# A change to a kernel

A Trainium2 kernel in raw Bass. Each change is traced through the code before it is run; then its result is given, and at the end why.

## The inputs

From the reference program:

~~~python
D_MODEL = 1024
BATCH = 1
SEQ = 256
DEPTH = 1
GRID_W = 64
CTX_LEN = 256
D_MIX = D_MODEL
CONV_CH = D_MIX // 2
CONV_WIDTH = 31
N_HEADS = 8
HEAD_DIM = (D_MIX - CONV_CH) // N_HEADS
ATTN_W = N_HEADS * HEAD_DIM
NA_ROWS = 8
NA_COLS = 16
QB_W = 16
KB_W = 32
N_EXPERTS = 16
D_EXPERT = 2048
EC_FACTOR = 2
N_MOD = 6
EPS = 1e-6
NEG_INF = -1e30
W_IN_COLS = 2 * CONV_CH + 3 * ATTN_W
DEPTH_2 = 2
CHUNK = 64
Q_BLOCK = 128
N_A_LAYERS = DEPTH_2 // 2
N_B_LAYERS = DEPTH_2 - N_A_LAYERS
NEG = -1e30
A_HEADS = 16
A_HEAD_DIM = D_MODEL // A_HEADS
IDX_HEADS = 8
IDX_DIM = 64
TOPK_MAX = 256
A_IN_COLS = A_HEADS * A_HEAD_DIM + 2 * A_HEAD_DIM + IDX_HEADS * IDX_DIM + IDX_DIM + IDX_HEADS
N_BUCKETS = 32
MAX_DISTANCE = 128
B_HEADS = 16
QK_NOPE = 64
QK_ROPE = 32
QK_DIM = QK_NOPE + QK_ROPE
V_DIM = 64
KV_LORA = 256
Q_LORA = 384
ROPE_THETA = 10000.0
D_FF = 4 * D_MODEL
_drawn_inputs = setup_inputs
def setup_inputs(seed=0):
    out = dict(first_inputs(seed))
    for name, value in second_inputs(seed + 1).items():
        if name != "x":
            out[name + "_2"] = value
    return out
def setup_inputs(seed=0):
    import zlib
    import numpy as np
    out = dict(_drawn_inputs(seed))
    spreads = {}
    factors = {'norm_mix_g': 3.491,
     'conv_b': 2.843,
     'conv_ln_g': 3.9,
     'conv_ln_b': 3.824,
     'rpb': 5.154,
     'norm_ffn_g': 2.805,
     'a_q_norm_2': 8.0,
     'a_k_norm_2': 8.0,
     'kv_norm_2': 8.0,
     'kv_lora_norm_2': 8.0,
     'k_norm_2': 8.0,
     'b_attn_norm_2': 8.0,
     'b_q_lora_norm_2': 8.0,
     'b_q_norm_2': 8.0}
    for name, (base, spread) in spreads.items():
        noise = np.random.default_rng([zlib.crc32(name.encode()), seed]).standard_normal(out[name].shape)
        drawn = base * np.exp(spread * noise) if base else spread * noise
        out[name] = jnp.asarray(drawn.astype(out[name].dtype))
    for name, factor in factors.items():
        out[name] = (out[name] * factor).astype(out[name].dtype)
    return out
~~~

## The kernel

This version passes the check below. Parts that the changes do not touch are left out, as marked.

~~~python
from contextlib import ExitStack
import numpy as np
import concourse.bass as bass
from concourse import mybir
F32 = mybir.dt.float32
F32R = mybir.dt.float32r
ALU = mybir.AluOpType
ACT = mybir.ActivationFunctionType
AX = mybir.AxisListType.X
P = 128
T = 256
NT = T // P
D = 1024
KD = D // P
# ... lines 15 to 17 left out
GRID_W = 64
# ... lines 19 to 23 left out
HD = 64
RPB_R, RPB_C = 2 * NA_ROWS - 1, 2 * NA_COLS - 1
L_CTX = 256
N_EXP = 16
D_EXP = 2048
CAP = 2 * T // N_EXP
CHUNK = 64
HEADS = 16
# ... lines 32 to 36 left out
REL = 2 * T - 1
QK_NOPE, QK_ROPE, QK_DIM = 64, 32, 96
KV_LORA, Q_LORA = 256, 384
D_FF = 4 * D
# ... lines 41 to 43 left out
FC = 512
N_FC = D_FF // FC
C_ID, C_TRI, C_ONE, C_IOTA, C_COL, C_CHK, C_COS, C_SIN, C_REV, C_CHR, C_END = (
    0, 128, 256, 384, 416, 480, 608, 672, 736, 864, 992)
V_C, V_CC, V_MIX, V_FFN, V_A, V_KV, V_B, V_MLP = 0, 8, 16, 24, 32, 40, 48, 56
V_CB, V_LG, V_LB, V_KVL, V_QL, V_AQ, V_AK, V_KN, V_QN, V_END = 72, 76, 80, 84, 86, 89, 90, 91, 92, 93
# ... lines 50 to 62 left out
    pos = np.arange(T, dtype=np.float32)
# ... lines 64 to 79 left out
class Banks:
    def __init__(self, full, free, chunk_used):
        self.full, self.free, self.chunk_used = full, free, chunk_used
        self.fills, self.signals, self.at, self.last, self.marks = [0] * 8, [0] * 8, {}, 7, {}
    def add(self, name, chunk=None, among=range(8)):
# ... lines 85 to 87 left out
        self.last = b
# ... lines 89 to 91 left out
    def mark(self, name):
        self.marks[name] = list(self.fills)
    def bank(self, name):
        return self.at[name][0]
    def filled(self, name):
        b, _, n, chunk = self.at[name]
        return (self.full[b], n) if chunk is None else (self.chunk_used, chunk + 1)
    def fill_sem(self, name):
        return self.full[self.at[name][0]]
    def drain_sem(self, name):
        return self.free[self.at[name][0]]
    def wait_free(self, eng, name):
# ... lines 104 to 112 stand in the diff
        self.eng, self.sem, self.n, self.turn = eng, sem, 0, 0
    def __call__(self, ins):
        ins.then_inc(self.sem, 1)
        self.n += 1
        self.eng.wait_ge(self.sem, self.turn + self.n)
# ... lines 118 to 121 left out
def two_blocks(nc, I, out, rel_scratch):
    ctx = ExitStack()
    with ctx:
        def sb(name, shape, dtype=F32, scope=ctx):
            return scope.enter_context(nc.sbuf_tensor(name, shape, dtype))
        sems = {}
        def sem(name):
            if name not in sems:
                sems[name] = ctx.enter_context(nc.semaphore(name))
            return sems[name]
        REGIONS = {"ring": [SLOTS, SLOT], "xn": [NT, D], "feat": [4096], "big": [6144], "mid": [4096], "low": [4096],
# ... lines 133 to 136 left out
        con = sb("con", [P, C_END])
# ... lines 138 to 144 left out
        A2 = sb("A2", [P, KD])
        B2 = sb("B2", [P, KD])
# ... lines 147 to 154 stand in the diff
            v = region[:, at:at + n]
            if len(shape) == 2:
                v = v.rearrange("p (a b) -> p a b", a=shape[0])
            if len(shape) == 3:
                v = v.rearrange("p (a b c) -> p a b c", a=shape[0], b=shape[1])
            return v
        taken = [0]
        def stat(n):
            taken[0] += n
# ... lines 164 to 175 stand in the diff
        vpad = cut(big, 4096, 4, T + 2 * PAD)
# ... lines 177 to 186 left out
        tmp = prob[:, 0:512]
        G, Gw, gfin = cut(big, 0, NT, 512), cut(big, 1024, NT, 512), cut(big, 2048, D)
        xsT, sgx, hid, hidT, ysb = (cut(mid, 0, KD, CAP), mid[:, 256:768], mid[:, 768:1280], cut(mid, 1280, 4, P),
                                    mid[:, 1792:2304])
        S4, gst = mid[:, 2304:2560], cut(mid, 2560, NT, 4, CAP)
        affT, work16 = mid[0:N_EXP, 2816:3072], mid[0:N_EXP, 3072:3328]
# ... lines 193 to 196 left out
        hA2 = parts(feat_r, 0, KD, T)
        strips = cut(big, 0, HEADS, 384)
# ... lines 199 to 204 left out
        hkv, hb = parts(feat_r, 0, KD, T), parts(mid_r, 0, KD, T)
        ckr, dq = cut(xnf, 0, NT, KV_LORA + QK_ROPE), cut(xnf, 576, NT, Q_LORA)
# ... lines 207 to 231 left out
        FIRST_EXP = len(chunks)
        PER_EXP = 12
        chunks += [None] * (PER_EXP * N_EXP)
        FIRST_SPLIT = len(chunks)
        A_CUTS = [(1024, 1536), (1536, A_COLS), (0, 512), (512, 1024)]
        pa_c = [chunk(cols(I["a_w_in_2"][0], a, b)) for a, b in A_CUTS]
# ... lines 238 to 241 left out
        ukv_c = chunk(cols(I["w_ukv_2"], 0, HEADS * 2 * HD))
# ... lines 243 to 246 left out
        def mlp_chunk(layer, c, down):
            return first_mlp[layer] + (2 * c + 2 - (c == N_FC - 1) if down else max(2 * c - 1, 0))
# ... lines 249 to 274 left out
        chunk_used = sem("chunk_used")
        banks = Banks([sem(f"bank_full{b}") for b in range(8)], [sem(f"bank_free{b}") for b in range(8)], chunk_used)
        def group(*names, chunk=None, among=range(8)):
            for i, name in enumerate(names):
                banks.add(name, chunk if i == len(names) - 1 else None, among)
# ... lines 280 to 284 left out
        banks.last = 5
# ... lines 286 to 292 left out
        def attention_groups(pre, n):
            group(f"{pre}S0", f"{pre}S1")
            for i in range(n + 1):
# ... lines 296 to 299 left out
                if i:
                    group(f"{pre}O{i - 1}")
        N_AT = 16
# ... lines 303 to 311 stand in the diff
        for i in range(2, 4):
            group(f"pa{i}0", f"pa{i}1", chunk=pa_c[i])
        group(*(f"q2T{i}" for i in range(4)))
        attention_groups("sa", N_AT)
        for n in range(2):
# ... lines 317 to 323 stand in the diff
        group(*(f"ukv{t}{n}" for t in range(NT) for n in range(4)), chunk=ukv_c)
# ... lines 325 to 336 left out
            return 1, T, (first, first + 2)
# ... lines 338 to 344 stand in the diff
        def local_step(i):
# ... lines 346 to 362 left out
        def drained(name):
            b, n, _, _ = banks.at[name]
            return banks.free[b], n + 1
        def bk(name):
            return bank[banks.bank(name)]
        GATE, UP, MISC, TURN = bank[0], bank[1], bank[2], bank[3]
        SUM = bank[4:8]
        def mvec(m, who, k):
# ... lines 371 to 376 stand in the diff
        lg_m, lg_s, lg_r = stat(NT), stat(NT), stat(NT)
        hs = [stat(NT * HEADS) for _ in range(3)]
# ... lines 379 to 383 left out
        def _(sp):
# ... lines 385 to 408 left out
            def stream_mlp(layer):
# ... lines 410 to 415 left out
                stream_split(mlp_chunk(layer, N_FC - 1, True), mlp_src(layer, N_FC - 1, True))
            stream_mlp(0)
# ... lines 418 to 426 stand in the diff
            for v, g in ((V_KN, I["k_norm_2"].rearrange("(a d) -> a d", a=1)), (V_QN, I["b_q_norm_2"])):
                pool.dma_start(v_rows[v:v + 1, 0:QK_DIM], g).then_inc(sem("ld_gains"), 16)
                pool.dma_start(v_rows[v:v + 1, QK_DIM:P], g[:, 0:P - QK_DIM]).then_inc(sem("ld_gains"), 16)
            pool.wait_ge(chunk_used, 4)
            rpb = I["rpb"]
            for qr in range(T // GRID_W):
                for h in range(NA_HEADS):
# ... lines 434 to 436 left out
                    dst = bias[p0:p0 + GRID_W, qr // 2, h, :].rearrange("p (r c) -> p r c", c=GRID_W)
                    pool.dma_start(dst, src).then_inc(sem("ld_bias"), 16)
# ... lines 439 to 448 stand in the diff
                pool.tensor_tensor(low_part(n, width), loaded(n, width), high(n, width).bitcast(F32), ALU.subtract)\
                    .then_inc(sem("w_low"), 1)
            def weights_low_mlp(layer):
# ... lines 452 to 454 left out
                with pool.Fori(0, (N_FC - 2) // 3) as b:
# ... lines 456 to 463 stand in the diff
                pool.wait_ge(sem("selected"), t + 1)
                b = strips[:, :, 0:n] if t else bias0
                pool.tensor_tensor(b, strips[:, :, P * (1 - t):P * (1 - t) + n],
                                   selm[:, t, 0:n].unsqueeze(1).to_broadcast([P, HEADS, n]), ALU.add).then_inc(sem("sa_bias"), 1)
# ... lines 468 to 476 left out
        def _(act):
# ... lines 478 to 503 left out
# ... lines 504 to 515 stand in the diff
            act.wait_ge(*drained("vT"))
            act.wait_ge(sem("sc_zero"), 1)
            act.activation(sc[:, :, 0:2].rearrange("p k w -> p w k"),
                           vT[:, 0:2 * KD].rearrange("p (w k) -> p w k", w=2), ACT.Silu).then_inc(sem("silu_c"), 1)
# ... lines 520 to 522 left out
            act.dma_start(rel_scratch, rel_rows[0:HEADS, :]).then_inc(sem("rel_saved"), 16)
# ... lines 524 to 539 left out
            act.wait_ge(sem("rel_saved"), 16)
# ... lines 541 to 579 left out
            def weights_high(n, b=0):
                width = width_of(n)
                full, count = landed(n)
                act.wait_ge(full, b * (16 * 6 // RAW) + count)
                act.wait_ge(chunk_used, b * 6 + (n - RAW + 1))
                act.activation(high(n, width), loaded(n, width), ACT.Copy).then_inc(sem("w_high"), 1)
            def parts_high(name, dst, n=4, v=None):
                for i in range(n):
                    act.wait_ge(*banks.filled(f"{name}{i}"))
                    if v is None:
                        last = act.activation(dst[0][:, 2 * i:2 * i + 2, :],
                                              bk(f"{name}{i}")[:, :].rearrange("p (a b) -> p a b", a=2), ACT.Copy)
                    else:
                        for k in (2 * i, 2 * i + 1):
                            last = act.activation(dst[0][:, k, :], bk(f"{name}{i}")[:, (k % 2) * T:(k % 2 + 1) * T], ACT.Copy,
                                                  scale=vT[:, v + k:v + k + 1])
                    last.then_inc(sem("hi_out"), 1)
            def mlp_units(layer):
# ... lines 598 to 610 left out
                with act.Fori(0, (N_FC - 2) // 3) as b:
                    for i in range(3):
                        n = mlp_chunk(layer, 2 + i, False)
# ... lines 614 to 621 stand in the diff
                                      accum_out=lg_s[:, t:t + 1])
            last.then_inc(banks.drain_sem("lg"), 1)
# ... lines 624 to 639 stand in the diff
                act.activation(pa[:, 1, a:b], bk(f"pa{i}1")[:, 0:b - a], ACT.Copy).then_inc(banks.drain_sem(f"pa{i}1"), 1)
            def head_rms(name, n, scale, count):
                act.wait_ge(sem(name + "_ss"), count)
                act.activation(hs[1][:, 0:n], hs[0][:, 0:n], ACT.Sqrt, bias=eps, scale=scale)\
                    .then_inc(sem(name + "_root"), 1)
# ... lines 645 to 655 left out
            for i in (2, 3):
                project_out(i)
                head_rms("qk", 16, 1.0 / HD, i)
# ... lines 659 to 683 stand in the diff
            rms("rkv", ckr, cut(prob, 0, NT, KV_LORA), KV_LORA)
            rms("rq", dq, cut(prob, 512, NT, Q_LORA), Q_LORA)
            ss_kr = norms["rkr"][0]
            for t in range(NT):
                last = act.activation(cut(prob, 1300, NT, QK_ROPE)[:, t, :], ckr[:, t, KV_LORA:], ACT.Square,
                                      accum_out=ss_kr[:, t:t + 1])
# ... lines 690 to 696 left out
                last.then_inc(sem("hi_out"), 1)
# ... lines 698 to 717 left out
            def heads_out(name, dst, v, pairs):
                for i in pairs:
                    act.wait_ge(*banks.filled(f"{name}{i}"))
                    act.activation(dst[0:QK_DIM, 2 * i:2 * i + 2, :],
                                   bk(f"{name}{i}")[0:QK_DIM, :].rearrange("p (a b) -> p a b", a=2), ACT.Copy,
                                   scale=vT[0:QK_DIM, v:v + 1]).then_inc(banks.drain_sem(f"{name}{i}"), 1)
            heads_out("k3T", kT3, V_KN, range(8))
# ... lines 725 to 736 stand in the diff
            def need(n, turn=0):
                pe.wait_ge(slot_full[n % SLOTS], 16 * (n // SLOTS + 1) + turn)
            def used(ins):
# ... lines 740 to 753 stand in the diff
                    last = pe.matmul(bk(name)[:, 0:width], hT[:, k, n0:n0 + P], w[:, k, 0:width],
# ... lines 755 to 797 left out
            for m in range(4):
                last = pe.transpose(bk("cw")[:, m * P:m * P + TAPS], cw_rows[0:TAPS, m * P:(m + 1) * P],
# ... lines 800 to 809 stand in the diff
# ... lines 810 to 882 left out
            for n, c in enumerate(wo1):
# ... lines 884 to 891 stand in the diff
# ... lines 892 to 907 left out
            pe.wait_ge(*drained("mkT"))
            banks.wait_free(pe, "pos")
# ... lines 910 to 919 stand in the diff
                    for t in range(NT):
                        last = pe.matmul(MISC[:, k * CAP:(k + 1) * CAP], xn[:, t, k * P:(k + 1) * P],
                                         G[:, t, bass.ds(e * CAP, CAP)], start=(t == 0), stop=(t == NT - 1),
                                         skip_group_check=True)
# ... lines 924 to 955 left out
                pe.wait_ge(sem("ex_y"), e + 1)
                for t in range(NT):
# ... lines 958 to 966 stand in the diff
                need_split(pa_c[i])
# ... lines 968 to 1028 left out
            def mlp(layer):
                n0 = 2 * N_FC * layer
                def up(c, turn=0, turn_n=0):
                    n = mlp_chunk(layer, c, False)
                    need_split(n, turn_n)
                    for m in range(4):
                        if m % 2 == 0 and n0 + 2 * c + m // 2 > 1:
                            pe.wait_ge(sem("ml_relu"), n0 + 2 * c + m // 2 - 1 + turn)
                        for k in range(KD):
                            last = split_product(bank[m // 2][:, (m % 2) * T:(m % 2 + 1) * T],
                                                 [w[:, k, m * P:(m + 1) * P] for w in split_as(n, KD, FC)],
                                                 [h[:, k, :] for h in hA2], k == 0, k == KD - 1)
                        if m == 1:
                            last.then_inc(sem("ml_up"), 1)
                    used(last)
                def down(c, turn=0, turn_n=0):
                    n = mlp_chunk(layer, c, True)
                    need_split(n, turn_n)
                    pe.wait_ge(sem("ml_unit"), n0 + 2 * c + 2 + turn)
                    for t in range(NT):
                        for d in range(2):
                            for kk in range(4):
# ... lines 1051 to 1056 stand in the diff
                down(0)
                with pe.Fori(0, (N_FC - 2) // 3) as b:
                    for i in range(3):
# ... lines 1060 to 1074 stand in the diff
            pe.wait_ge(sem("lat_n"), 1)
# ... lines 1076 to 1116 left out
            attend("la", pair_step, la_scores, la_outputs)
# ... lines 1118 to 1125 stand in the diff
        @block.vector
        def _(dve):
# ... lines 1128 to 1140 stand in the diff
            def parts_low(name, dst, n=4, v=None):
                for i in range(n):
                    dve.wait_ge(*hi_out(f"{name}{i}"))
# ... lines 1144 to 1150 left out
            def plain(name, dst, n):
                for i in range(n):
                    dve.wait_ge(*banks.filled(f"{name}{i}"))
                    dve.tensor_copy(dst[:, 2 * i:2 * i + 2, :], split(bk(f"{name}{i}")[:, :], 2))\
# ... lines 1155 to 1161 stand in the diff
            dve.wait_ge(*drained("vT"))
# ... lines 1163 to 1170 stand in the diff
                dve.tensor_tensor(modrow[:, r, :], bk(f"mod{r}")[:, :], brow[:, r, :], ALU.add)\
# ... lines 1172 to 1225 left out
                last = dve.tensor_copy(B2[:, 4 * j:4 * j + 4], modT[:, n // 4, :, n % 4, 0])
# ... lines 1227 to 1235 stand in the diff
            link(last)
# ... lines 1237 to 1282 left out
            for n in range(2):
                for t in range(NT):
                    dve.wait_ge(*banks.filled(f"wo{t}{n}"))
                    dve.tensor_tensor(tmp, bk(f"wo{t}{n}")[:, :], g1bc[:, 512 * n:512 * n + 512], ALU.mult)\
                        .then_inc(banks.drain_sem(f"wo{t}{n}"), 1)
# ... lines 1288 to 1297 stand in the diff
                    last = dve.tensor_scalar(hA[:, k, :], bk(f"x2T{i}")[:, (k % 2) * T:(k % 2 + 1) * T],
                                             A2[:, k:k + 1], B2[:, k:k + 1], ALU.mult, ALU.add)
                last.then_inc(banks.drain_sem(f"x2T{i}"), 1)
            dve.wait_ge(*banks.filled("lg"))
            dve.tensor_reduce(lg_m, split(bk("lg")[:, 0:NT * N_EXP], NT), AX, ALU.max, negate=True).then_inc(sem("lg_max"), 1)
# ... lines 1303 to 1312 left out
            dve.tensor_copy(affT, bk("affT")[0:N_EXP, 0:T]).then_inc(banks.drain_sem("affT"), 1)
# ... lines 1314 to 1317 left out
            dve.tensor_copy(mk, split(bk("mkT")[:, 0:NT * N_EXP], NT)).then_inc(banks.drain_sem("mkT"), 1)
            dve.wait_ge(*drained("mkT"))
            dve.wait_ge(*banks.filled("pos"))
            dve.tensor_tensor(posm, split(bk("pos")[:, 0:NT * N_EXP], NT), mk, ALU.mult).then_inc(banks.drain_sem("pos"), 1)
# ... lines 1322 to 1332 left out
            with dve.Fori(0, N_EXP) as e:
# ... lines 1334 to 1341 left out
                dve.tensor_copy(S4, TURN[:, 0:T]).then_inc(sem("ex_scat"), 1)
                dve.wait_ge(sem("ex_silu"), e + 1)
                dve.wait_ge(chunk_used, e * PER_EXP + FIRST_EXP + 8)
# ... lines 1345 to 1370 stand in the diff
                dve.wait_ge(*banks.filled(f"pa{i}0"))
# ... lines 1372 to 1429 left out
            def sa_bias(i, s):
                t, n, _ = tile_step(i)
                dve.wait_ge(sem("sa_bias"), t + 1)
# ... lines 1433 to 1450 stand in the diff
                        dve.wait_ge(sem("ml_relu"), 2 * blocks + (2 * N_FC * layer + 2 * c + half + 1))
                        r = relu_sb[half]
                        hi, lo = (u[:, 2 * half:2 * half + 2, :].rearrange("p a b -> p (a b)") for u in uT[c % 3])
                        link(dve.tensor_tensor(r, r, r, ALU.mult))
                        link(dve.tensor_copy(hi, r))
                        dve.tensor_tensor(lo, r, hi.bitcast(F32), ALU.subtract).then_inc(sem("ml_unit"), 1)
                units(0)
                units(1)
                n_links = link.n
                with dve.Fori(0, (N_FC - 2) // 3) as b:
                    for i in range(3):
                        link.turn = 12 * b
# ... lines 1463 to 1491 stand in the diff
                    last = lo_part(dst, k0 + k, bk(name)[:, k * T:(k + 1) * T], v)
# ... lines 1493 to 1555 left out
            def la_mask(i, s):
# ... lines 1557 to 1564 stand in the diff
# ... lines 1565 to 1580 left out
    scratch = nc.dram_tensor("rel_scratch", (HEADS, REL), F32, kind="Internal").ap()
# ... lines 1582 to 1584 left out
~~~

## The check

Each version is built for the chip and then run in the instruction-level simulator with its race detector on. The run must end, and the outputs must be finite and agree with the reference within bounds. A version can fail by a data race, a semaphore race, a deadlock, NaN or inf, wrong values, a read of memory that it has not written, or a refusal by the build. The simulator fills memory that was never written with NaN and refuses most reads of bytes that still belong to an earlier tile. The race detector takes semaphore waits and drains, with what follows from them, as order. Queue order serves between TensorE's matmuls and transposes, except in the row-tile case below; on another engine it does not order a compute instruction's write after an earlier compute instruction's read, whatever the distance. It also counts as data races, when nothing orders them, two engines on one PSUM bank and 32-partition quadrant, reads included; two matmuls from different row tiles of one tiling mode into one bank and quadrant; and two Pool instructions in which different Q7 cores both read or both write the same 16 partitions, the cores being counted from each operand's start partition. A wait on an engine's compute instruction covers its earlier compute instructions. Most reads of SBUF or PSUM bytes last written under another tensor's name are refused, padding included.

## Change 1, to the kernel above

~~~diff
--- before.py
+++ after.py
@@ -104,9 +104,9 @@
         b, n, _, _ = self.at[name]
         if n:
             eng.wait_ge(self.free[b], n)
-    def wait_all_free(self, eng, mark):
+    def wait_all_free(self, eng, mark, among=range(8)):
         for b, n in enumerate(self.marks[mark]):
-            if n:
+            if n and b in among:
                 eng.wait_ge(self.free[b], n)
 class Link:
     def __init__(self, eng, sem):
@@ -147,8 +147,7 @@
         wr = sb("wr", [P, KD, N_EXP])
         kn_bc = sb("kn_bc", [P, QK_ROPE])
         qn_bc = sb("qn_bc", [P, QK_ROPE])
-        st = sb("st", [P, 461])
-        zero = sb("zero", [1, P])
+        st = sb("st", [P, 466])
         bank = [ctx.enter_context(nc.psum_tensor(f"bank{b}", [P, 512], F32)) for b in range(8)]
         def cut(region, at, *shape):
             n = int(np.prod(shape))
@@ -164,12 +163,12 @@
             return st[:, taken[0] - n:taken[0]]
         ident, tri, ones, reverse, chkmask_r = (con[:, c:c + P] for c in (C_ID, C_TRI, C_ONE, C_REV, C_CHR))
         iota, colmask, chkmask = con[:, C_IOTA:C_IOTA + CAP], con[:, C_COL:C_COL + GRID_W], con[:, C_CHK:C_CHK + P]
-        eps = stat(1)
+        eps, warm = stat(1), stat(1)
         ctxt = cut(low, 0, NT, D)
         sg = cut(low, 2048, 4, T)
         acc = cut(low, 3072, 4, T)
         ytm = cut(low, 2048, NT, CONV_CH)
-        g1bc, g2bc = cut(low, 0, D), cut(low, 1024, D)
+        g1bc, g2y = cut(low, 0, D), low[:, 1024:1536]
         hx = cut(feat, 0, KD, 512)
         mixT = cut(feat, 0, KD, T)
         bias = cut(big, 0, NT, NA_HEADS, T)
@@ -303,9 +302,10 @@
         attention_groups("na", N_AT)
         for n in range(2):
             group(f"wo0{n}", f"wo1{n}", chunk=wo1[n])
-        group(*(f"x2T{i}" for i in range(4)), "lg", "affT", "mkT", "pos")
+        banks.mark("sums")
+        group(*(f"x2T{i}" for i in range(4)), "lg", "affT", "mkT", "pos", among=range(4))
         banks.mark("experts")
-        group(*(f"hT{i}" for i in range(4)))
+        group(*(f"hT{i}" for i in range(4)), among=range(6))
         for i in range(2):
             group(f"pa{i}0", f"pa{i}1", chunk=pa_c[i])
         group("qiT0", "qiT1", "wi", "kkT", "ix0", "ix1", "ix2", "ix3", "ix4", "ix5")
@@ -317,7 +317,7 @@
             group(f"ao0{n}", f"ao1{n}", chunk=wo2[n])
         group(*(f"m0T{i}" for i in range(4)))
         banks.mark("mlp0")
-        group(*(f"bT{i}" for i in range(4)))
+        group(*(f"bT{i}" for i in range(4)), among=range(6))
         group("ckr0", "ckr1", chunk=dkv_c)
         group("dq0", "dq1", chunk=dq_c)
         group("ckvT", "dqT0", "dqT1")
@@ -338,7 +338,7 @@
         def sparse_heads(i):
             first = 4 * (i % 8 // 2) + i % 2
             return slice(first, first + 3, 2)
-        in_parts = [f"{g}{i}" for g, n in (("hT", 4), ("m0T", 4), ("bT", 4)) for i in range(n)]
+        in_parts = [f"{g}{i}" for g, n in (("hT", 4), ("m0T", 4), ("bT", 4), ("bTq", 4)) for i in range(n)]
         in_parts += ["ckvT", "dqT0", "dqT1"] + [f"m1T{i}" for i in range(4)]
         def hi_out(name):
             return sem("hi_out"), in_parts.index(name) + 1
@@ -371,6 +371,7 @@
             n = 2 * m + k // 4
             return modT[:, n // 4, k % 4, n % 4, who:who + 1]
         norms = {n: tuple(stat(NT) for _ in range(3)) for n in ("rx", "rc", "r2", "rf", "ra", "rm0", "rb", "rm1", "rkv", "rq", "rkr")}
+        half_ss = stat(NT * 2).rearrange("p (t d) -> p t d", t=NT)
         ln_st, ln_mv, ln_sd, ln_r = stat(2 * 6), stat(2 * 2), stat(2), stat(2)
         top8 = stat(8)
         aff, mk, posm = (stat(NT * N_EXP).rearrange("p (t e) -> p t e", t=NT) for _ in range(3))
@@ -418,9 +419,10 @@
             for n in range(first_mlp[0] + 2 * N_FC, first_mlp[1]):
                 stream_split(n, chunks[n])
             stream_mlp(1)
-            sp.wait_ge(sem("x_out"), 1)
-            sp.dma_start(out[0].rearrange("(t p) d -> p t d", p=P), x[:, :, :]).then_inc(sem("st_out"), 16)
-            sp.wait_ge(sem("st_out"), 16)
+            for t in range(NT):
+                sp.wait_ge(sem("x_out"), t + 1)
+                sp.dma_start(out[0, t * P:(t + 1) * P, :], x[:, t, :]).then_inc(sem("st_out"), 16)
+            sp.wait_ge(sem("st_out"), 16 * NT)
         @block.gpsimd
         def _(pool):
             pool.memset(brow[:, :, :], 0.0).then_inc(sem("brow_zero"), 1)
@@ -439,10 +441,6 @@
             pool.wait_ge(sem("x1"), 1)
             gf = I["norm_final_g"].rearrange("(a d) -> a d", a=1)
             pool.dma_start(gfin, gf.to_broadcast([P, D])).then_inc(sem("ld_gfin"), 16)
-            pool.wait_ge(sem("xf"), 1)
-            pool.wait_ge(sem("rel_saved"), 16)
-            pool.dma_start(strips, bass.AP(rel_scratch.tensor, 0, [[1, P], [REL, HEADS], [1, 384]]))\
-                .then_inc(sem("ld_strips"), 16)
             def weights_low(n, turn=0):
                 width = width_of(n)
                 pool.wait_ge(sem("w_high"), n - FIRST_SPLIT + 1 + turn)
@@ -456,8 +454,14 @@
                     for i in range(6):
                         weights_low(n + 3 + i, 6 * b)
                 weights_low(n + 2 * N_FC - 1)
-            for n in pa_c:
-                weights_low(n)
+            weights_low(pa_c[0])
+            weights_low(pa_c[1])
+            pool.wait_ge(sem("xf"), NT)
+            pool.wait_ge(sem("rel_saved"), 16)
+            pool.dma_start(strips, bass.AP(rel_scratch.tensor, 0, [[1, P], [REL, HEADS], [1, 384]]))\
+                .then_inc(sem("ld_strips"), 16)
+            weights_low(pa_c[2])
+            weights_low(pa_c[3])
             pool.wait_ge(sem("ld_strips"), 16)
             for t in range(NT):
                 n = P * (t + 1)
@@ -504,12 +508,18 @@
             act.dma_start(wr[:, :, :], I["w_router"][0].rearrange("(k p) e -> p k e", p=P)).then_inc(sem("ld_wr"), 16)
             for dst, src in ((kn_bc, I["k_norm_2"].rearrange("(a d) -> a d", a=1)), (qn_bc, I["b_q_norm_2"])):
                 act.dma_start(dst[:, :], src[:, QK_NOPE:].to_broadcast([P, QK_ROPE])).then_inc(sem("ld_kn"), 16)
-            def rms(name, src, junk, width):
+            def warm_root():
+                link(act.activation(warm, eps, ACT.Sqrt))
+            def rms(name, src, junk, width, ready=None):
                 ss, rs, _ = norms[name]
                 for t in range(NT):
-                    last = act.activation(junk[:, t, 0:width], src[:, t, 0:width], ACT.Square, accum_out=ss[:, t:t + 1])
-                link(last)
-                act.activation(rs, ss, ACT.Sqrt, bias=eps, scale=1.0 / width).then_inc(sem(name + "_root"), 1)
+                    for w in ready(t) if ready else ():
+                        act.wait_ge(*w)
+                    link(act.activation(junk[:, t, 0:width], src[:, t, 0:width], ACT.Square, accum_out=ss[:, t:t + 1]))
+                    act.activation(rs[:, t:t + 1], ss[:, t:t + 1], ACT.Sqrt, bias=eps, scale=1.0 / width)\
+                        .then_inc(sem(name + "_root"), 1)
+            def residual_done(name):
+                return lambda t: [drained(f"{name}{t}{n}") for n in range(2)]
             act.wait_ge(sem("eps"), 1)
             act.wait_ge(sem("ld_x"), 16)
             rms("rx", x, xn, D)
@@ -614,8 +624,8 @@
                         weights_high(n + 1, b)
                         weights_high(n + 2, b)
                         units(2 + i, 3 * b)
-            act.wait_ge(sem("x1"), 1)
-            rms("r2", x, xn, D)
+            warm_root()
+            rms("r2", x, xn, D, lambda t: [(sem("x1"), t + 1)])
             act.wait_ge(sem("lg_max"), 1)
             for t in range(NT):
                 last = act.activation(aff[:, t, :], bk("lg")[:, t * N_EXP:(t + 1) * N_EXP], ACT.Exp, bias=lg_m[:, t:t + 1],
@@ -624,16 +634,22 @@
             with act.Fori(0, N_EXP) as e:
                 act.wait_ge(chunk_used, e * PER_EXP + FIRST_EXP + 4)
                 act.activation(sgx, GATE[:, :], ACT.Silu).then_inc(sem("ex_silu"), 1)
-                act.wait_ge(chunk_used, e * PER_EXP + FIRST_EXP + 12)
-                act.activation(ysb, TURN[:, :], ACT.Copy).then_inc(sem("ex_y"), 1)
+            warm_root()
             weights_high(pa_c[0])
             weights_high(pa_c[1])
-            act.wait_ge(sem("x2"), 1)
-            rms("rf", x, xn, D)
-            act.wait_ge(sem("xf"), 1)
-            rms("ra", x, xn, D)
+            ss, rs, _ = norms["rf"]
+            for t in range(NT):
+                act.wait_ge(sem("ex_sum"), NT * (N_EXP - 1) + t + 1)
+                for d in range(2):
+                    last = act.activation(xn[:, t, 512 * d:512 * d + 512], SUM[2 * t + d][:, :], ACT.Square,
+                                          accum_out=half_ss[:, t, d:d + 1])
+                last.then_inc(sem("rf_halves"), 1)
+            for t in range(NT):
+                act.wait_ge(sem("rf_ss"), t + 1)
+                act.activation(rs[:, t:t + 1], ss[:, t:t + 1], ACT.Sqrt, bias=eps, scale=1.0 / D).then_inc(sem("rf_root"), 1)
+            rms("ra", x, xn, D, lambda t: [(sem("xf"), t + 1)])
+            parts_high("hT", hA2, v=V_A)
             weights_high(pa_c[2])
-            parts_high("hT", hA2, v=V_A)
             def project_out(i):
                 a, b = A_CUTS[i]
                 act.wait_ge(*banks.filled(f"pa{i}1"))
@@ -659,25 +675,25 @@
                 weights_high(pa_c[i] + RAW)
             attend("sa", tile_step, lambda i: sa_out(i, 0), lambda i: sem("sa_hi"))
             weights_high(wo2[0] + RAW)
-            for n in range(2):
-                for t in range(NT):
-                    act.wait_ge(*drained(f"ao{t}{n}"))
-            rms("rm0", x, xn, D)
+            warm_root()
+            rms("rm0", x, xn, D, residual_done("ao"))
+            parts_high("m0T", hA2, v=V_MLP)
             weights_high(wo2[1] + RAW)
-            parts_high("m0T", hA2, v=V_MLP)
             mlp_units(0)
             weights_high(dkv_c)
             weights_high(dq_c)
-            act.wait_ge(sem("xm0"), 1)
-            rms("rb", x, xn, D)
-            weights_high(ukv_c)
-            for i in range(4):
-                act.wait_ge(*banks.filled(f"bT{i}"))
-                for k in (2 * i, 2 * i + 1):
-                    for dst, v in ((hkv, V_KV), (hb, V_B)):
+            warm_root()
+            rms("rb", x, xn, D, lambda t: [(sem("xm0"), t + 1)])
+            for name, dst, v in (("bT", hkv, V_KV), ("bTq", hb, V_B)):
+                for i in range(4):
+                    act.wait_ge(*banks.filled(f"bT{i}"))
+                    if name == "bTq":
+                        act.wait_ge(sem("kv_lo"), i + 1)
+                    for k in (2 * i, 2 * i + 1):
                         last = act.activation(dst[0][:, k, :], bk(f"bT{i}")[:, (k % 2) * T:(k % 2 + 1) * T], ACT.Copy,
                                               scale=vT[:, v + k:v + k + 1])
-                last.then_inc(sem("hi_out"), 1)
+                    last.then_inc(sem("hi_out"), 1)
+            weights_high(ukv_c)
             weights_high(uq_c[0])
             for name in ("ckr0", "ckr1", "dq0", "dq1"):
                 act.wait_ge(*drained(name))
@@ -725,12 +741,10 @@
             heads_out("q3T", qT3, V_QN, range(4))
             attend("la", pair_step, lambda i: la_out(i, 0), lambda i: sem("la_hi"))
             weights_high(first_mlp[1] + 1)
-            for n in range(2):
-                for t in range(NT):
-                    act.wait_ge(*drained(f"bo{t}{n}"))
-            rms("rm1", x, xn, D)
+            warm_root()
+            rms("rm1", x, xn, D, residual_done("bo"))
+            parts_high("m1T", hA2, v=V_MLP + KD)
             weights_high(first_mlp[1] + 2)
-            parts_high("m1T", hA2, v=V_MLP + KD)
             mlp_units(1)
         @block.tensor
         def _(pe):
@@ -740,14 +754,18 @@
                 ins.then_inc(chunk_used, 1)
             def end(ins, name):
                 ins.then_inc(chunk_used if banks.at[name][3] is not None else banks.fill_sem(name), 1)
-            def turn_tokens(src, name, n=4, order=ident):
-                for i in range(n):
-                    banks.wait_free(pe, f"{name}{i}")
-                    for k in (2 * i, 2 * i + 1):
-                        for t in range(NT):
+            def turn_tokens(src, name, n=4, order=ident, ready=None):
+                for t in range(NT):
+                    if ready:
+                        pe.wait_ge(sem(ready), t + 1)
+                    for i in range(n):
+                        if t == 0:
+                            banks.wait_free(pe, f"{name}{i}")
+                        for k in (2 * i, 2 * i + 1):
                             c = (k % 2) * T + t * P
                             last = pe.transpose(bk(f"{name}{i}")[:, c:c + P], src[:, t, k * P:(k + 1) * P], order)
-                    end(last, f"{name}{i}")
+                        if t == NT - 1:
+                            end(last, f"{name}{i}")
             def token_major(name, hT, w, n0, width):
                 banks.wait_free(pe, name)
                 for k in range(w.shape[1]):
@@ -800,10 +818,8 @@
                                     ident[0:TAPS, 0:TAPS])
             end(last, "cw")
             mod_turn(0)
-            pe.wait_ge(sem("rx_xn"), 1)
-            turn_tokens(xn, "xT")
-            pe.wait_ge(sem("rc_xn"), 1)
-            turn_tokens(ctxt, "cT")
+            turn_tokens(xn, "xT", ready="rx_xn")
+            turn_tokens(ctxt, "cT", ready="rc_xn")
             pe.wait_ge(*drained("xT3"))
             pe.wait_ge(*drained("cT3"))
             def feature_major(name, n, width):
@@ -884,8 +900,12 @@
                 need(c)
                 for t in range(NT):
                     token_major(f"wo{t}{n}", mixT, held(c, KD), t * P, 512)
-            pe.wait_ge(sem("r2_xn"), 1)
-            turn_tokens(xn, "x2T")
+            turn_tokens(xn, "x2T", ready="r2_xn")
+            banks.wait_all_free(pe, "sums", range(4, 8))
+            for t in range(NT):
+                for d in range(2):
+                    pe.matmul(SUM[2 * t + d][:, :], ident, x[:, t, 512 * d:512 * d + 512], start=True, stop=False,
+                              skip_group_check=True)
             pe.wait_ge(*drained("x2T3"))
             pe.wait_ge(sem("ld_wr"), 16)
             banks.wait_free(pe, "lg")
@@ -910,10 +930,7 @@
             pe.matmul(bk("pos")[:, 0:N_EXP], tri, mk[:, 0, :], start=True, stop=True)
             pe.matmul(bk("pos")[:, N_EXP:2 * N_EXP], ones, mk[:, 0, :], start=True, stop=False)
             end(pe.matmul(bk("pos")[:, N_EXP:2 * N_EXP], tri, mk[:, 1, :], start=False, stop=True), "pos")
-            banks.wait_all_free(pe, "experts")
-            pe.wait_ge(sem("zeros"), 1)
-            for b in range(4):
-                pe.matmul(SUM[b][:, :], zero[:, :], con[0:1, 0:512], start=True, stop=False, skip_group_check=True)
+            banks.wait_all_free(pe, "experts", range(4))
             pe.wait_ge(sem("slots"), 1)
             with pe.Fori(0, N_EXP) as e:
                 for k in range(KD):
@@ -958,9 +975,8 @@
                     for d in range(2):
                         last = pe.matmul(SUM[2 * t + d][:, :], S4[64 * d:64 * d + 64, t * P:(t + 1) * P],
                                          ysb[64 * d:64 * d + 64, :], start=False, stop=False, skip_group_check=True)
-                last.then_inc(sem("ex_sum"), 1)
-            pe.wait_ge(sem("ra_xn"), 1)
-            turn_tokens(xn, "hT")
+                    last.then_inc(sem("ex_sum"), 1)
+            turn_tokens(xn, "hT", ready="ra_xn")
             pe.wait_ge(*drained("hT3"))
             def project(i):
                 a, b = A_CUTS[i]
@@ -1051,6 +1067,8 @@
                                 last = split_product(SUM[2 * t + d][:, :], [u[:, kk, t * P:(t + 1) * P] for u in uT[c % 3]],
                                                      [w[:, kk, 512 * d:512 * d + 512] for w in split_as(n, 4, D)],
                                                      c == 0 and kk == 0, c == N_FC - 1 and kk == 3)
+                        if c == N_FC - 1 and t == 0:
+                            last.then_inc(sem("ml_tile0"), 1)
                     used(last)
                 up(0)
                 up(1)
@@ -1060,15 +1078,13 @@
                         up(2 + i, 6 * b, 6 * b)
                         down(1 + i, 6 * b, 6 * b)
                 down(N_FC - 1)
-            pe.wait_ge(sem("rm0_xn"), 1)
-            turn_tokens(xn, "m0T")
+            turn_tokens(xn, "m0T", ready="rm0_xn")
             pe.wait_ge(*drained("m0T3"))
             banks.wait_all_free(pe, "mlp0")
             mlp(0)
-            pe.wait_ge(sem("rb_xn"), 1)
-            turn_tokens(xn, "bT")
-            pe.wait_ge(*drained("bT3"))
+            turn_tokens(xn, "bT", ready="rb_xn")
             for c, name, hT, width in ((dkv_c, "ckr", hkv, KV_LORA + QK_ROPE), (dq_c, "dq", hb, Q_LORA)):
+                pe.wait_ge(*((sem("kv_lo"), 4) if name == "ckr" else drained("bT3")))
                 need_split(c)
                 for t in range(NT):
                     token_major_split(f"{name}{t}", hT, split_as(c, KD, width), t * P, width)
@@ -1118,8 +1134,7 @@
             for i in range(N_AT):
                 pe.wait_ge(*drained(f"laO{i}"))
             out_product("bo", wo3, boT)
-            pe.wait_ge(sem("rm1_xn"), 1)
-            turn_tokens(xn, "m1T")
+            turn_tokens(xn, "m1T", ready="rm1_xn")
             pe.wait_ge(*drained("m1T3"))
             banks.wait_all_free(pe, "mlp1")
             mlp(1)
@@ -1128,13 +1143,11 @@
             link = Link(dve, sem("dve_order"))
             def split(ap, a):
                 return ap.rearrange("p (a b) -> p a b", a=a)
-            def normed(name, dst, src, width):
+            def normed(name, dst, src, width, t):
                 _, rs, rr = norms[name]
-                dve.wait_ge(sem(name + "_root"), 1)
-                link(dve.reciprocal(rr, rs))
-                for t in range(NT):
-                    last = dve.tensor_scalar(dst[:, t, 0:width], src[:, t, 0:width], rr[:, t:t + 1], None, ALU.mult)
-                return last
+                dve.wait_ge(sem(name + "_root"), t + 1)
+                link(dve.reciprocal(rr[:, t:t + 1], rs[:, t:t + 1]))
+                return dve.tensor_scalar(dst[:, t, 0:width], src[:, t, 0:width], rr[:, t:t + 1], None, ALU.mult)
             def lo_part(dst, k, src, v):
                 return dve.scalar_tensor_tensor(out=dst[1][:, k, :], in0=src, scalar=vT[:, v + k:v + k + 1],
                                                 in1=dst[0][:, k, :].bitcast(F32), op0=ALU.mult, op1=ALU.subtract)
@@ -1155,7 +1168,6 @@
                         .then_inc(banks.drain_sem(f"{name}{i}"), 1)
             dve.memset(eps, EPS).then_inc(sem("eps"), 1)
             dve.memset(sc[:, :, :], 0.0).then_inc(sem("sc_zero"), 1)
-            dve.memset(zero[:, :], 0.0).then_inc(sem("zeros"), 1)
             dve.memset(vpad[:, :, :], 0.0).then_inc(sem("pad_zero"), 1)
             dve.wait_ge(*banks.filled("vT"))
             dve.tensor_copy(vT[:, :], bk("vT")[:, 0:V_END]).then_inc(banks.drain_sem("vT"), 1)
@@ -1163,8 +1175,10 @@
             link(dve.memset(vT[QK_NOPE:QK_DIM, V_KN:V_QN + 1], 1.0))
             dve.tensor_scalar(vT[0:QK_DIM, V_QN:V_QN + 1], vT[0:QK_DIM, V_QN:V_QN + 1], QK_DIM ** -0.5, None, ALU.mult)\
                 .then_inc(sem("qk_gain"), 1)
-            normed("rx", xn, x, D).then_inc(sem("rx_xn"), 1)
-            normed("rc", ctxt, ctxt, D).then_inc(sem("rc_xn"), 1)
+            for t in range(NT):
+                normed("rx", xn, x, D, t).then_inc(sem("rx_xn"), 1)
+            for t in range(NT):
+                normed("rc", ctxt, ctxt, D, t).then_inc(sem("rc_xn"), 1)
             def mod_row(r):
                 dve.wait_ge(*banks.filled(f"mod{r}"))
                 dve.wait_ge(sem("ld_brow"), 32)
@@ -1227,9 +1241,9 @@
             link(last)
             for i in range(4):
                 dve.wait_ge(*banks.filled(f"bc{i}"))
-                dst = g1bc if i < 2 else g2bc
-                dve.tensor_copy(dst[:, 512 * (i % 2):512 * (i % 2 + 1)], bk(f"bc{i}")[:, :])\
-                    .then_inc(banks.drain_sem(f"bc{i}"), 1)
+                rows = slice(0, P) if i < 2 else slice(64 * (i - 2), 64 * (i - 1))
+                dst = g1bc[:, 512 * i:512 * (i + 1)] if i < 2 else g2y[rows, :]
+                dve.tensor_copy(dst, bk(f"bc{i}")[rows, :]).then_inc(banks.drain_sem(f"bc{i}"), 1)
             for t in range(NT):
                 dve.wait_ge(*banks.filled(f"yc{t}"))
                 last = dve.bn_stats(ln_st[:, 6 * t:6 * t + 6], bk(f"yc{t}")[:, :])
@@ -1288,10 +1302,12 @@
                     dve.wait_ge(*drained(f"wo{t}{n}"))
                     xs = x[:, t, 512 * n:512 * n + 512]
                     last = dve.tensor_tensor(xs, xs, tmp, ALU.add)
-                    if (n, t) != (1, 1):
+                    if n == 0:
                         link(last)
-            last.then_inc(sem("x1"), 1)
-            normed("r2", xn, x, D).then_inc(sem("r2_xn"), 1)
+                    else:
+                        last.then_inc(sem("x1"), 1)
+                        dve.wait_ge(sem("x1"), t + 1)
+                        normed("r2", xn, x, D, t).then_inc(sem("r2_xn"), 1)
             for i in range(4):
                 dve.wait_ge(*banks.filled(f"x2T{i}"))
                 for k in (2 * i, 2 * i + 1):
@@ -1345,26 +1361,25 @@
                 dve.tensor_tensor(hid, sgx, UP[:, :], ALU.mult).then_inc(sem("ex_hid"), 1)
                 dve.wait_ge(sem("ex_turn_h"), e + 1)
                 dve.tensor_copy(hidT, split(TURN[:, :], 4)).then_inc(sem("ex_hidT"), 1)
+                dve.wait_ge(chunk_used, e * PER_EXP + FIRST_EXP + 12)
+                dve.tensor_tensor(ysb, TURN[:, :], g2y, ALU.mult).then_inc(sem("ex_y"), 1)
             assert link.n == n0 + 1
             link.turn, link.n = 0, n0 + N_EXP
-            dve.wait_ge(sem("ex_sum"), N_EXP)
-            for t in range(NT):
+            ss, rs, rr = norms["rf"]
+            for t in range(NT):
+                dve.wait_ge(sem("rf_halves"), t + 1)
+                dve.tensor_tensor(ss[:, t:t + 1], half_ss[:, t, 0:1], half_ss[:, t, 1:2], ALU.add).then_inc(sem("rf_ss"), 1)
+            dve.wait_ge(sem("ld_gfin"), 16)
+            for t in range(NT):
+                dve.wait_ge(sem("rf_root"), t + 1)
+                link(dve.reciprocal(rr[:, t:t + 1], rs[:, t:t + 1]))
                 for d in range(2):
-                    link(dve.tensor_tensor(tmp, SUM[2 * t + d][:, :], g2bc[:, 512 * d:512 * d + 512], ALU.mult))
-                    xs = x[:, t, 512 * d:512 * d + 512]
-                    last = dve.tensor_tensor(xs, xs, tmp, ALU.add)
-                    if (t, d) != (1, 1):
-                        link(last)
-            last.then_inc(sem("x2"), 1)
-            dve.wait_ge(sem("rf_root"), 1)
-            _, rs, rr = norms["rf"]
-            link(dve.reciprocal(rr, rs))
-            dve.wait_ge(sem("ld_gfin"), 16)
-            for t in range(NT):
-                last = dve.scalar_tensor_tensor(out=x[:, t, :], in0=x[:, t, :], scalar=rr[:, t:t + 1], in1=gfin,
-                                                op0=ALU.mult, op1=ALU.mult)
-            last.then_inc(sem("xf"), 1)
-            normed("ra", xn, x, D).then_inc(sem("ra_xn"), 1)
+                    cs = slice(512 * d, 512 * d + 512)
+                    last = dve.scalar_tensor_tensor(out=x[:, t, cs], in0=SUM[2 * t + d][:, :], scalar=rr[:, t:t + 1],
+                                                    in1=gfin[:, cs], op0=ALU.mult, op1=ALU.mult)
+                last.then_inc(sem("xf"), 1)
+            for t in range(NT):
+                normed("ra", xn, x, D, t).then_inc(sem("ra_xn"), 1)
             parts_low("hT", hA2, v=V_A)
             def project_out(i):
                 a, b = A_CUTS[i]
@@ -1433,18 +1448,18 @@
                 b = strips[:, sparse_heads(i), 0:n] if t else bias0[:, sparse_heads(i), :]
                 link(dve.tensor_tensor(s, s, b, ALU.add))
             attend("sa", tile_step, sa_bias, sa_out)
-            def residual(name):
+            def residual(name, norm):
                 for n in range(2):
                     for t in range(NT):
                         dve.wait_ge(*banks.filled(f"{name}{t}{n}"))
                         xs = x[:, t, 512 * n:512 * n + 512]
                         dve.tensor_tensor(xs, xs, bk(f"{name}{t}{n}")[:, :], ALU.add)\
                             .then_inc(banks.drain_sem(f"{name}{t}{n}"), 1)
-                for n in range(2):
-                    for t in range(NT):
-                        dve.wait_ge(*drained(f"{name}{t}{n}"))
-            def mlp(layer, norm, done):
-                normed(f"rm{layer}", xn, x, D).then_inc(sem(f"rm{layer}_xn"), 1)
+                        if n == 1:
+                            for m in range(2):
+                                dve.wait_ge(*drained(f"{name}{t}{m}"))
+                            normed(norm, xn, x, D, t).then_inc(sem(norm + "_xn"), 1)
+            def mlp(layer, done, norm=None):
                 parts_low(f"m{layer}T", hA2, v=V_MLP + KD * layer)
                 def units(c, blocks=0):
                     for half in range(2):
@@ -1463,29 +1478,36 @@
                         units(2 + i, 3 * b)
                 link.turn = 0
                 link.n = n_links + 12 * ((N_FC - 2) // 3)
-                dve.wait_ge(chunk_used, mlp_chunk(layer, N_FC - 1, True) + 1)
-                for t in range(NT):
+                for t in range(NT):
+                    if t == 0:
+                        dve.wait_ge(sem("ml_tile0"), layer + 1)
+                    else:
+                        dve.wait_ge(chunk_used, mlp_chunk(layer, N_FC - 1, True) + 1)
                     for d in range(2):
                         xs = x[:, t, 512 * d:512 * d + 512]
                         last = dve.tensor_tensor(xs, xs, SUM[2 * t + d][:, :], ALU.add)
-                last.then_inc(sem(done), 1)
-            residual("ao")
-            mlp(0, "rm0", "xm0")
-            normed("rb", xn, x, D).then_inc(sem("rb_xn"), 1)
-            for i in range(4):
-                dve.wait_ge(*hi_out(f"bT{i}"))
-                for k in (2 * i, 2 * i + 1):
-                    for dst, v in ((hkv, V_KV), (hb, V_B)):
+                    last.then_inc(sem(done), 1)
+                    if norm:
+                        dve.wait_ge(sem(done), t + 1)
+                        normed(norm, xn, x, D, t).then_inc(sem(norm + "_xn"), 1)
+            residual("ao", "rm0")
+            mlp(0, "xm0", "rb")
+            for name, dst, v in (("bT", hkv, V_KV), ("bTq", hb, V_B)):
+                for i in range(4):
+                    dve.wait_ge(*hi_out(f"{name}{i}"))
+                    for k in (2 * i, 2 * i + 1):
                         last = lo_part(dst, k, bk(f"bT{i}")[:, (k % 2) * T:(k % 2 + 1) * T], v)
-                last.then_inc(banks.drain_sem(f"bT{i}"), 1)
+                    last.then_inc(sem("kv_lo") if name == "bT" else banks.drain_sem(f"bT{i}"), 1)
             for name, dst, width in (("ckr", ckr, KV_LORA + QK_ROPE), ("dq", dq, Q_LORA)):
                 for t in range(NT):
                     dve.wait_ge(*banks.filled(f"{name}{t}"))
                     dve.tensor_copy(dst[:, t, :], bk(f"{name}{t}")[:, 0:width]).then_inc(banks.drain_sem(f"{name}{t}"), 1)
             for name in ("ckr0", "ckr1", "dq0", "dq1"):
                 dve.wait_ge(*drained(name))
-            normed("rkv", ckr, ckr, KV_LORA)
-            normed("rq", dq, dq, Q_LORA).then_inc(sem("lat_n"), 1)
+            for name, dst, width in (("rkv", ckr, KV_LORA), ("rq", dq, Q_LORA)):
+                for t in range(NT):
+                    last = normed(name, dst, dst, width, t)
+            last.then_inc(sem("lat_n"), 1)
             for name, dst, v, k0, nk in (("ckvT", ckvT, V_KVL, 0, 2), ("dqT0", dqT, V_QL, 0, 2), ("dqT1", dqT, V_QL, 2, 1)):
                 dve.wait_ge(*hi_out(name))
                 for k in range(nk):
@@ -1557,8 +1579,8 @@
                 n = s.shape[2]
                 link(dve.tensor_tensor(s[:, :, n - P:n], s[:, :, n - P:n], chkmask.unsqueeze(1).to_broadcast([P, 2, P]), ALU.add))
             attend("la", pair_step, la_mask, la_out)
-            residual("bo")
-            mlp(1, "rm1", "x_out")
+            residual("bo", "rm1")
+            mlp(1, "x_out")
 _INS = ["x", "c", "ctx", "c_ctx", "w_mod", "b_mod", "norm_mix_g", "w_in", "conv_w", "conv_b", "conv_ln_g", "conv_ln_b", "rpb",
         "w_out", "norm_ffn_g", "w_router", "w_gate", "w_up", "w_down", "norm_final_g", "rel_bias_2", "a_attn_norm_2",
         "a_w_in_2", "a_q_norm_2", "a_k_norm_2", "a_w_o_2", "kv_norm_2", "w_dkv_2", "kv_lora_norm_2", "w_ukv_2", "k_norm_2",
~~~

### Trace

1. The hunks, in order.
- `wait_all_free` takes a bank filter. `zero` is dropped, `st` grows from 461 to 466, and `warm` and `g2y` (low 1024:1536) replace `g2bc`.
- Banks: a new mark `"sums"`; x2T, lg, affT, mkT and pos go among banks 0-3; hT and bT go among 0-5.
- `in_parts` gains bTq, and `half_ss` is new.
- SP stores each tile on `x_out`.
- Pool: the strips load moves after two `weights_low` calls and waits `xf` >= NT.
- ACT: `rms` runs per tile, `warm_root` is added, rf squares come from PSUM, the ysb copy leaves, and `weights_high` calls move.
- PE: `turn_tokens` is tile-outer, SUM is seeded with x by identity, and `ex_sum` counts per tile. `ml_tile0` and `kv_lo` are new.
- DVE: `normed` runs per tile, g2 is folded into ysb, and the residual and mlp tails run per tile.

2. Space and counters. New stats are `warm` 1 and `half_ss` NT*2 = 4, and 461 + 5 = 466. `zero` leaves, so SBUF shrinks. `zeros` and `x2` lose both their increments and their printed waits. This closes.

3. Seeding of SUM. `pe.matmul(SUM[2 * t + d][:, :], ident, x[...], start=True` covers four banks, all 512 columns and 128 partitions, so every later `start=False` adds onto written bits. Is x complete? `turn_tokens(xn, "x2T", ready="r2_xn")` has already waited `r2_xn` 1 and 2. DVE issues those after both halves of x[:, t], and a wait covers earlier DVE work. Are banks 4-7 free? `wait_all_free(pe, "sums", range(4, 8))` waits for every fill before the mark, the wo banks included, and no group after the mark takes 6 or 7 until after hT. The groups up to pos stay in 0-3. Closed.

4. Row tiles. The seed uses K=128, while the expert scatter uses K=64 at rows 0 or 64. SUM[2t] only receives rows 0-63 and SUM[2t+1] only rows 64-127, so two row tiles of one mode never meet in a bank. The seed is of another mode and in queue order.

5. g2 folding. The old result was x + g2*SUM with columns 512d..512d+511 from bc2 and bc3. The new `rows = slice(64 * (i - 2), 64 * (i - 1))` gives i=2 rows 0-63 and i=3 rows 64-127. ysb rows 64d feed SUM[2t+d], so the half matches. All 128 rows of g2y are written before `ysb, TURN, g2y`. One operand is PSUM and one is SBUF, which is legal for VectorE.

6. Expert loop. DVE writes ysb after `chunk_used` e*12+FIRST_EXP+12, a PE instruction later than expert e-1's scatter, so the old reads are covered. For e=0, e=7 and e=15 PE waits `ex_y` e+1 before scattering and before TURN is reused. sgx: ACT's rewrite at e+1 waits a chunk that follows PE's wait on `ex_hid`. No link is added in the loop, so `assert link.n == n0 + 1` holds. No wait cycle: the down chunks need only hidT, which DVE issues before the new wait.

7. Final norm. `ex_sum` reaches 32; ACT waits 31 for t=0 and 32 for t=1. At 31 PE may still write banks 6 and 7, while ACT reads 4 and 5. Does DVE meet ACT on SUM? DVE reads SUM after `rf_root` t+1, and both roots follow all four squares on ACT, so no bank is shared at once. `half_ss` goes through `rf_halves` to the add, then `rf_ss` to ACT. The seed's read of x precedes the overwrite, through `ex_sum`. The result is (x + g2·y)·rr·gfin, as before.

8. hT on banks 4 and 5. These were read as SUM outside the fills count. `ra_xn` 1 comes after both tiles' `xf`, so the reads are done.

9. Tile-outer transposes. All four banks of a name stay open over both tiles. Could two names share a bank? Four consecutive adds among 4, 6 or 8 banks should give four different ones if the picker cycles; lines 85 to 87 are left out. Each transpose writes its own 128 columns and nothing accumulates, so clearing bits does no harm.

10. Residual. For "ao" the fills run 00, 10, 01, 11. At t=0, n=1 DVE waits both drains, then `rm0_root` 1; ACT needs only ao00 and ao01 drained. PE's m0T may need the bank of ao11, which DVE drains afterwards without needing m0T. ACT writes xn[:, 0] as junk while ao11 may still run; a two-part operand of 4096 columns does not fit xn's 2048, and the split weights' placement is in left-out lines.

11. wo loop: for n=1 `x1` replaces the link. The next `tmp` write follows `dve.wait_ge(sem("x1"), t + 1)`, so its earlier read is ordered. The gfin load on `x1` >= 1 follows the bias reads on DVE.

12. MLP tail. `ml_tile0` is incremented once per layer, on the last matmul for tile 0, and DVE waits layer+1. DVE then reads banks 4 and 5 while PE writes 6 and 7. bT among 0-5 after `rb_xn` 1 touches only finished banks; ckr and dq may land on 6 or 7, but `kv_lo` 4 lies after DVE's reads of them. DVE's wait for `rb_root` needs ACT past `weights_high(dq_c)`, whose wait is on PE chunks that do not depend on DVE's tail.

13. bT split. ACT bT i, then DVE low i on `hi_out`, then ACT bTq i on `kv_lo` i+1, then DVE bTq i on `hi_out`. Each bank alternates by waits; ACT's bTq0 may meet DVE's bT3, on a different bank. The `in_parts` order hT, m0T, bT, bTq, ckvT, dqT, m1T matches ACT's printed issue order.

14. Pool order. The `weights_low` order pa0..pa3 is kept and ACT's `w_high` order too, so counts hold. Strips spans big 0:6144 over G and gfin; `xf` >= 2 follows their reads. Where `low_part` lies is left out; ACT already wrote the high halves before rf.

15. Output: `x_out` 1 and 2 release the two row halves; `st_out` ends at 32.

16. Forecast. No printed line breaks. The riskiest access is the reuse of SUM banks outside the fills count, closed by `ra_xn`, `rb_xn` and `kv_lo`. A pass is expected; the residue lies in unprinted region layouts.

Verdict before the run: it passes the check (chance of passing: 77 in 100).

### Result

The version passed the check.

## Why change 1 passed

A near version failed with a data race:

~~~text
PsumBankConflict: PSUM bank conflict (core 0): PE WRITE(bank6) and the earlier DVE READ(bank6) both use PSUM bank 6, partitions 0-31, and nothing orders them: the earlier instruction is DVE instruction #665 and engine PE is only synchronized with DVE instructions through #664.
Prior Instruction I-6260 : DVE TensorTensor wait:S[chunk_used]>=233 out=[dt.float32@x_set+1024:[[2048, 128], [1, 512]]] in=[dt.float32@x_set+1024:[[2048, 128], [1, 512]], dt.float32@bank6_set:[[512, 128], [1, 512]]] op=AluOpType.add 
[cut]
~~~

From that version to this one:

~~~diff
--- before.py
+++ after.py
@@ -306,5 +306,5 @@
         group(*(f"x2T{i}" for i in range(4)), "lg", "affT", "mkT", "pos", among=range(4))
         banks.mark("experts")
-        group(*(f"hT{i}" for i in range(4)))
+        group(*(f"hT{i}" for i in range(4)), among=range(6))
         for i in range(2):
             group(f"pa{i}0", f"pa{i}1", chunk=pa_c[i])
@@ -318,5 +318,5 @@
         group(*(f"m0T{i}" for i in range(4)))
         banks.mark("mlp0")
-        group(*(f"bT{i}" for i in range(4)))
+        group(*(f"bT{i}" for i in range(4)), among=range(6))
         group("ckr0", "ckr1", chunk=dkv_c)
         group("dq0", "dq1", chunk=dq_c)
~~~

The easiest place to break is the tail of `mlp(0, "xm0", "rb")`. DVE adds `SUM[2 * t + d]` into x one tile at a time: t=0 reads banks 4 and 5, t=1 reads banks 6 and 7. After t=0 it raises `rb_xn` to 1, and `turn_tokens(xn, "bT", ready="rb_xn")` lets PE transpose then, while DVE has still to read banks 6 and 7. The SUM reads increment no `bank_free` semaphore, so `wait_free` cannot see them. With `group(*(f"bT{i}" for i in range(4)), among=range(6))` bT stays off those banks: banks 4 and 5 were read before `rb_xn` 1.

The near version lacked that bound. Its message names a DVE read of bank6 into x offset 1024, which is t=1, d=0, after `chunk_used` >= 233, with PE synchronized only through #664. #664 is likely the normalization that raised `rb_xn` to 1. The PE instruction is cut off; it is likely a bT transpose.

ckr and dq may use banks 6 and 7, since PE first waits `kv_lo` 4, which DVE reaches after its SUM reads.

For hT the same bound looks unneeded: `ra_xn` 1 follows both tiles' `xf`. That version was not run. The rule, one PSUM bank and quadrant for one engine at a time, is in the check and the message.

On a chip. No chip run of this version is shown, and a pass in the simulator leaves that open.

The trace in hindsight. Step 12 decided it: bT among 0-5 after `rb_xn` 1 meets only banks already read, and `kv_lo` 4 covers ckr and dq. Step 16 is incomplete where it calls the SUM reuse "closed by `ra_xn`, `rb_xn` and `kv_lo`". The two versions differ only in the two `among=range(6)` bounds, so the near one had those waits and still raced on bank 6. Step 1 is wrong in one detail: only `g2y` replaces `g2bc`, while `warm` is a new statistic, as step 2 counts it.

Steps 9 and 13 rest on the left-out bank picker, steps 10 and 14 on left-out region layouts, and parts of steps 6 and 12 on left-out waits. The pass settles these doubts for the simulator only.

To carry over. When a per-tile signal lets PE start before DVE has read all accumulator banks, check which banks the next fills may take, because reads that increment no bank semaphore are invisible to the bank bookkeeping.
